# A change to a kernel

A Trainium2 kernel in raw Bass. Each change is traced through the code before it is run; then its result is given, and at the end why.

## The inputs

From the reference program:

~~~python
D_MODEL = 1024
BATCH = 1
SEQ = 1024
DEPTH = 1
DEC_BATCH = 8
DEC_SEQ = 1
PAST_LEN = 2048
PAGE_SIZE = 128
N_HEADS = 8
N_KV_HEADS = 2
GQA = N_HEADS // N_KV_HEADS
HEAD_DIM = 64
NSA_WIDTH = N_HEADS * HEAD_DIM
KV_WIDTH = 2 * N_KV_HEADS * HEAD_DIM
N_GATES = 3 * N_HEADS
CMP_LEN = 32
CMP_STRIDE = 16
CMP_RATIO = CMP_LEN // CMP_STRIDE
SEL_BLOCK = 64
N_SELECT = 16
WINDOW = 512
Q_BLOCK = 128
SSM_WIDTH = D_MODEL - NSA_WIDTH
SSM_GROUP = 16
SSM_GROUPS = SSM_WIDTH // SSM_GROUP
SSM_STATE = 64
MIX_WIDTH = NSA_WIDTH + SSM_WIDTH
IN_WIDTH = NSA_WIDTH + 3 * KV_WIDTH + N_GATES + SSM_WIDTH
D_FF = (D_MODEL * 11 // 4 + 127) // 128 * 128
CONV_W = 3
EPS = 1e-6
NEG = -1e30
BIG = 1e30
kernel_name = 'nsa_s5_hybrid_convffn_step'
~~~

The reference program's inputs, by name, type and shape:

~~~text
x_prompt: float32 [1, 1024, 1024]
x_sample: float32 [8, 1, 1024]
cache_kv_cmp: float32 [1, 160, 128, 2, 2, 64]
cache_kv_sel: float32 [1, 160, 128, 2, 2, 64]
cache_kv_win: float32 [1, 8, 512, 2, 2, 64]
state_ssm_re: float32 [1, 8, 32, 64]
state_ssm_im: float32 [1, 8, 32, 64]
state_ffn_conv: float32 [1, 8, 2, 5632]
page_table: int32 [8, 16]
norm_mix: float32 [1, 1024]
w_in: float32 [1, 1024, 1816]
pe_cmp: float32 [1, 2, 32, 64]
w_cmp: float32 [1, 2, 32, 64, 64]
ssm_a_re: float32 [1, 32, 64]
ssm_a_im: float32 [1, 32, 64]
ssm_log_dt: float32 [1, 32]
ssm_b_re: float32 [1, 32, 64, 16]
ssm_b_im: float32 [1, 32, 64, 16]
ssm_c_re: float32 [1, 32, 16, 64]
ssm_c_im: float32 [1, 32, 16, 64]
ssm_d: float32 [1, 512]
w_glu: float32 [1, 512, 1024]
b_glu: float32 [1, 1024]
w_out: float32 [1, 1024, 1024]
norm_ffn: float32 [1, 1024]
w_up: float32 [1, 1024, 5632]
conv_w: float32 [1, 3, 5632]
conv_b: float32 [1, 5632]
w_down: float32 [1, 2816, 1024]
norm_final: float32 [1024]
~~~

## The kernel

This version passes the check below. Parts that the changes do not touch are left out, as marked.

~~~python
import concourse.bass as bass
from concourse import mybir
F32 = mybir.dt.float32
F32R = mybir.dt.float32r
BF16 = mybir.dt.bfloat16
I32 = mybir.dt.int32
U32 = mybir.dt.uint32
ALU = mybir.AluOpType
ACT = mybir.ActivationFunctionType
AX = mybir.AxisListType
P = 128
D_MODEL = 1024
SEQ = 1024
# ... lines 14 to 18 left out
NH, NKV, HD = 8, 2, 64
GQA = NH // NKV
# ... lines 21 to 33 left out
WIN = 512
G, PS, GC = 32, 64, 16
# ... lines 36 to 39 left out
NF = DFF // P
SCALE = HD ** -0.5
# ... lines 42 to 50 left out
def plan(nc, k):
# ... lines 52 to 60 left out
    k.ones, o = at("ones", [P, P], F32, o)
# ... lines 62 to 79 left out
    k.qT, o = at("qT", [HD, NH, TOK], F32, o)
# ... lines 81 to 83 left out
def stage_load(nc, k):
# ... lines 85 to 96 left out
    with nc.Block() as block:
# ... lines 98 to 104 left out
        def _(pool):
            pool.memset(k.ident[:], 0.0).then_inc(const_made, 1)
            pool.memset(k.ones[:], 1.0)
# ... lines 108 to 121 left out
            pool.affine_select(out=k.seen_cmp[:], in_=k.ones[:, 0:64], compare_op=ALU.is_ge, fill=0.0,
                               base=-31, pattern=[[-SUB, 64]], channel_multiplier=1).then_inc(const_made, 1)
        @block.scalar
        def _(act):
            for n, v in enumerate((k.dram["norm_mix"][0], k.dram["norm_ffn"][0], k.dram["norm_final"], k.dram["b_glu"][0])):
# ... lines 127 to 130 left out
            for t in range(NT):
                act.wait_ge(xt_ready, 2 * t + 1)
                act.activation(k.xT[:, 0:4, t * P:t * P + P], k.ps[:, (2 * t) % 8, :].rearrange("p (a b) -> p a b", a=4),
                               ACT.Copy).then_inc(xt_act, 1)
            act.wait_ge(vt_ready, 1)
            act.activation(k.vcol[:], k.ps[:, 1, 0:32], ACT.Copy)
            act.activation(k.ccol[:], k.ps[:, 1, 32:32 + 8 * NF].rearrange("p (a b) -> p a b", a=4), ACT.Copy)
        @block.tensor
        def _(pe):
            pe.wait_ge(const_made, 3)
            for t in range(NT):
                if t % 4 == 0:
                    pe.wait_ge(x_loaded[t // 4], 16 if t == 0 else 32)
                for half in range(2):
                    if t >= 4:
                        pe.wait_ge(xt_act if half == 0 else xt_dve, t - 3)
                    for a in range(4):
                        mm = pe.transpose(k.ps[:, (2 * t + half) % 8, a * P:a * P + P],
                                          k.xtok[:, t, (4 * half + a) * P:(4 * half + a + 1) * P], k.ident[:])
# ... lines 150 to 169 left out
def stage_norm(nc, k, tag, dst, gain, tmp):
# ... lines 171 to 177 left out
    with nc.Block() as block:
# ... lines 179 to 187 left out
        def _(pe):
            for a in range(KD):
                pe.wait_ge(squared, a + 1)
                for c in range(3):
                    mm = pe.matmul(k.ps[:, c, 0:TG], k.ones[:], sq[:, a % 2, c * TG:c * TG + TG],
# ... lines 193 to 205 left out
def stage_project(nc, k):
# ... lines 207 to 220 left out
    k.stores.append(k.cmp_rows_stored)
# ... lines 222 to 225 left out
    with nc.Block() as block:
        @block.sync
        def _(sp):
# ... lines 229 to 236 left out
            for t in range(NT):
                sp.wait_ge(left_act, NQ + t + 1)
                sp.wait_ge(left_dve, NQ + t + 1)
                for n, out in enumerate(outs):
                    first = 0 if n < 2 else SEQ - WIN
                    if t * P >= first:
                        rows_to(out[0, 0, t * P - first:(t + 1) * P - first].rearrange("t a h d -> t (a h d)"),
# ... lines 244 to 246 left out
            for n, out in enumerate((k.dram["s_kv_cmp"], k.dram["s_kv_sel"], None)):
# ... lines 248 to 252 left out
        def _(pe):
            for j, (kind, t) in enumerate(JOBS):
# ... lines 255 to 258 left out
                if t == 0:
                    pe.wait_ge({"q": w_q, "kv": w_kv, "u": w_u}[kind], 16)
                for a in range(KD):
                    on = dict(start=(a == 0), stop=(a == KD - 1))
                    if kind == "q":
# ... lines 264 to 266 left out
                    elif kind == "kv":
# ... lines 268 to 277 left out
        def leave(eng, copy, half, left):
            for j, (kind, t) in enumerate(JOBS):
                bank = 4 * (j % 2)
                eng.wait_ge(projected, j + 1)
                if kind == "q":
                    ins = copy(k.qT[:, 2 * t + half].rearrange("p (c t) -> p c t", c=3),
                               k.ps[HD * half:HD * half + HD, bank:bank + 3, 0:TG])
                elif kind == "kv":
                    n = P if t < NT else NB
                    ins = copy(k.kv[0:n, t, half * KVH:(half + 1) * KVH], k.ps[0:n, bank + half, 0:KVH])
                else:
                    s = slice(half * SSMW // 2, (half + 1) * SSMW // 2)
                    src = k.ps[0:(P if t < CH else NB), bank + half, 0:256]
                    if t < CH:
                        ins = copy(k.U[:, half * G // 2:(half + 1) * G // 2, CH - 1 - t, :],
# ... lines 293 to 297 left out
        def _(act):
            leave(act, lambda o, i: act.activation(o, i, ACT.Copy), 0, left_act)
# ... lines 300 to 302 left out
    k.stores.append((rows_out, n_rows_out[0]))
# ... lines 304 to 310 left out
def stage_compress(nc, k):
# ... lines 312 to 338 left out
    with nc.Block() as block:
# ... lines 340 to 371 left out
        def _(pe):
            def turn(j, f, n):
# ... lines 374 to 388 left out
            for j in range(NB + 1):
# ... lines 390 to 394 left out
                for f in range(FILLS + 2):
                    F = FILLS * j + f
                    if f < FILLS:
# ... lines 398 to 400 left out
                        turn(j, f, n)
# ... lines 402 to 421 left out
        def _(act):
            def shift(j, n):
# ... lines 424 to 426 left out
                act.activation(k.late[:, j % 2, :, :, 0:n],
                               k.ps[HD:P, 4 + 2 * (j % 2):6 + 2 * (j % 2), 0:2 * P].rearrange("p h (x n) -> p h x n", x=2)[:, :, :, 0:n],
                               ACT.Copy).then_inc(shifted, 1)
            move(act, lambda o, i: act.activation(o, i, ACT.Copy), 0, moved_act, shift)
        @block.vector
        def _(dve):
# ... lines 433 to 440 left out
            def combine(j, n):
# ... lines 442 to 445 left out
                for c in range(4):
                    x, h = c // 2, c % 2
                    first = k.ps[0:HD, 4 + 2 * (j % 2) + h, x * P:x * P + n - 1]
                    last = k.late[:, j % 2, h, x, 1:n]
                    if j == 0:
                        for copy in range(2):
                            ins = dve.scalar_tensor_tensor(k.kcp[:, c, copy, 0:n - 1], first, k.cbias[:, x:x + 1], last,
                                                           ALU.add, ALU.add)
                    else:
                        ins = dve.scalar_tensor_tensor(k.kcs[HD * h:HD * h + HD, x, j - 1, 0:n - 1], first,
# ... lines 456 to 458 left out
def stage_prompt_compressed(nc, k):
# ... lines 460 to 467 left out
    scored = nc.alloc_semaphore("pc_scored")
# ... lines 469 to 477 left out
    with nc.Block() as block:
        @block.tensor
        def _(pe):
            for kvh in range(NKV):
                mm = pe.transpose(k.ps[:, 6, kvh * HD:kvh * HD + HD],
                                  k.kcp[:, NKV + kvh].rearrange("d c n -> d (c n)"), k.ident[0:HD, 0:HD])
            mm.then_inc(v_turned, 1)
            def scores(i):
# ... lines 486 to 488 left out
                for h in range(NH):
                    pe.matmul(k.ps[:, bank, h * 64:h * 64 + 64], k.identb[:], k.mask_cmp[:, i, :], start=True, stop=False)
                    mm = pe.matmul(k.ps[:, bank, h * 64:h * 64 + 64], k.qT[:, h, i * P:i * P + P],
                                   k.kcp[:, h // GQA, 0, :], start=False, stop=True)
                mm.then_inc(scored, 1)
            def values(i):
# ... lines 495 to 506 left out
                for h in range(NH):
                    half = slice(64 * (h % 2), 64 * (h % 2) + 64)
                    mm = pe.matmul(k.ps[:, 4 + 2 * (i % 2) + h % 2, h // 2 * HD:h // 2 * HD + HD], k.pcT[half, i % 2, h // 2, :],
                                   k.vcp[half, h // GQA, :], start=True, stop=True)
                mm.then_inc(valued, 1)
            scores(0)
            for i in range(NT):
                if i + 1 < NT:
                    scores(i + 1)
                values(i)
        @block.scalar
        def _(act):
            def keep(i):
                bank = 4 + 2 * (i % 2)
                act.activation(k.oacc[:, i].rearrange("p (a b d) -> p a b d", a=4, b=2),
                               k.ps[:, bank:bank + 2, 0:4 * HD].rearrange("p b (a d) -> p a b d", a=4),
                               ACT.Copy).then_inc(kept, 1)
            act.wait_ge(v_turned, 1)
            act.activation(k.vcp[:], k.ps[:, 6, 0:P].rearrange("p (h d) -> p h d", h=NKV), ACT.Copy).then_inc(v_turned, 1)
            act.activation(k.glog[:, 0:NT], k.kv[:, 0:NT, 3 * KVW:], ACT.Exp, scale=-1.0)
            act.activation(k.glog[0:NB, NT], k.kv[0:NB, NT, 3 * KVW:], ACT.Exp, scale=-1.0).then_inc(gated, 1)
            for i in range(NT):
                act.wait_ge(less_max, i + 1)
                if i >= 2:
                    act.wait_ge(turned, i - 1)
                act.activation(k.pc[:, i % 2], k.sc[:, i % 2], ACT.Exp, scale=SCALE).then_inc(powered, 1)
                if i >= 1:
                    act.wait_ge(valued, i)
                    keep(i - 1)
            act.wait_ge(valued, NT)
            keep(NT - 1)
        @block.vector
        def _(dve):
            link = Link(nc, dve, "pc_link")
            dve.wait_ge(gated, 1)
            link(dve.tensor_scalar(k.glog[:, 0:NT], k.glog[:, 0:NT], 1.0, None, ALU.add))
            link(dve.tensor_scalar(k.glog[0:NB, NT], k.glog[0:NB, NT], 1.0, None, ALU.add))
            dve.reciprocal(k.gates[:, 0:NT], k.glog[:, 0:NT])
            link(dve.reciprocal(k.gates[0:NB, NT], k.glog[0:NB, NT]))
            def less(i):
                dve.wait_ge(scored, i + 1)
                s = k.ps[:, i % 2, :].rearrange("p (h n) -> p h n", h=NH)
                link(dve.tensor_reduce(k.st[:, i, 0], s, AX.X, ALU.max))
                if i >= 2:
                    dve.wait_ge(powered, i - 1)
                dve.tensor_tensor(k.sc[:, i % 2], s, bc(k.st[:, i, 0], 2, 64), ALU.subtract).then_inc(less_max, 1)
            def weigh(i):
                dve.wait_ge(powered, i + 1)
                p = k.pc[:, i % 2]
                if i == 0:
                    link(dve.tensor_tensor(p, p, bc(k.seen_cmp[:], 1, NH), ALU.mult))
                link(dve.tensor_reduce(k.st[:, i, 1], p, AX.X, ALU.add))
                link(dve.tensor_scalar(k.st[:, i, 2], k.st[:, i, 1], 1e-30, None, ALU.max))
                link(dve.reciprocal(k.st[:, i, 3], k.st[:, i, 2]))
                link(dve.tensor_tensor(k.st[:, i, 1], k.st[:, i, 3], k.gates[:, i, 0::3], ALU.mult))
                dve.tensor_tensor(p, p, bc(k.st[:, i, 1], 2, 64), ALU.mult).then_inc(weighed, 1)
            def turn_out(i):
                dve.wait_ge(turned, i + 1)
                if i >= 2:
                    dve.wait_ge(valued, i - 1)
                dve.tensor_copy(k.pcT[:, i % 2], k.ps[:, 2 + i % 2, :].rearrange("p (a q) -> p a q", a=4)).then_inc(turned_out, 1)
            less(0)
            for i in range(NT):
                if i + 1 < NT:
                    less(i + 1)
                weigh(i)
                turn_out(i)
def stage_attend(nc, k):
    at = k.at
    k.kT, _ = at("kT", [P, 2, NKV, SEQ], F32R, k.off_mix)
    k.topT, _ = at("topT", [P, 2, 2 * GQA, P], F32R, k.off_q)
    k.q_up, o = at("q_up", [P, 2, GQA, P], F32R, k.off_att - 2112)
    k.q_rest, o = at("q_rest", [P, 2, GQA, P], F32R, o)
    k.v1, o = at("v1", [P, NT, 2, NKV, HD + 1], F32, o)
    k.prob_sel, o = at("prob_sel", [P, NT, GQA, P], F32, o)
    k.prob_win, o = at("prob_win", [P, WIN // P + 1, GQA, P], F32, o)
    k.k_up, _ = at("k_up", [P, 4, 4 * P], F32R, o - 8192)
    k.minus1, o = at("minus1", [P, P], F32R, o)
    k.top, o = at("top", [P, 2, 2, GQA], F32, o)
    k.norm, o = at("norm", [P, 2, 2, GQA], F32, o)
    k.part, o = at("part", [P, 2, GQA, HD], F32, o)
    probs = [k.prob_sel, k.prob_win]
    TOPT = slice(HD, HD + 2 * GQA)
    k_turned = nc.alloc_semaphore("k_turned")
# ... lines 591 to 598 stand in the diff
    powered = nc.alloc_semaphore("a_powered")
    valued = nc.alloc_semaphore("a_valued")
# ... lines 601 to 606 stand in the diff
        out = []
        for br, bl in enumerate(blocks_of(i)):
# ... lines 609 to 620 stand in the diff
                scores += 1
                while looks * n_scores < n_looks * scores:
                    ORDER.append(nxt[looks])
                    looks += 1
            if br == 0 and g:
                ORDER.append(("value", g - 1, 1))
        if g + 1 < len(GROUPS):
            ORDER.append(("turn", g + 1))
        ORDER.append(("value", g, 0))
    ORDER.append(("value", len(GROUPS) - 1, 1))
    SCORES = [step[1:] for step in ORDER if step[0] == "score"]
    VALUES = [step[1:] for step in ORDER if step[0] == "value"]
    LOOKS = [step for step in ORDER if step[0] in ("look", "turn")]
    looks_before = {step[1]: n for n, step in enumerate(LOOKS) if step[0] == "turn"}
    def scores_to(g, br):
        return max(n for n, s in enumerate(SCORES) if s[:2] == (g, br)) + 1
    def look_banks(n):
        return 2 * (n % 2)
    with nc.Block() as block:
        @block.tensor
        def _(pe):
            for c in range(4):
                src = KVW * (1 + c // 2)
                for a in range(4):
                    t = 4 * (c % 2) + a
                    mm = pe.transpose(k.ps[:, c, a * P:a * P + P], k.kv[:, t, src:src + P], k.ident[:])
                mm.then_inc(k_turned, 1)
            pe.wait_ge(k_split, 16)
            looks = scores = 0
            for kind, g, *rest in ORDER:
                i, kvh = GROUPS[g]
# ... lines 652 to 658 stand in the diff
                    masks = {i: k.mask_new, **({i - WIN // P: k.mask_old} if br else {})}
                    for h in range(nh):
                        col = h * 2 * 4 * P // nh
                        for b0, nb in runs(bl, masks):
                            for lo in range(b0, b0 + nb, 4):
                                n = min(4, b0 + nb - lo)
                                for p0, p1 in pieces(col + (lo - bl[0]) * P, n * P):
                                    out = k.ps[:, look_banks(looks) + p0 // 512, p0 % 512:p0 % 512 + p1 - p0]
                                    tok = (bl[0] * P) + p0 - col
                                    mm = pe.matmul(out, k.q_up[:, g % 2, h0 + h, :], k.kT[:, br, kvh, tok:tok + p1 - p0],
                                                   start=True, stop=b0 not in masks)
                                    if b0 in masks:
                                        mm = pe.matmul(out, k.identb[:], masks[b0][:], start=False, stop=True)
                    mm.then_inc(looked, 1)
                    looks += 1
                elif kind == "turn":
                    pe.wait_ge(reduced, looks)
                    pe.transpose(k.ps[0:2 * GQA, look_banks(looks), 0:P], k.top[:, g % 2].rearrange("p b h -> p (b h)"),
                                 k.ident[:]).then_inc(looked, 1)
                    looks += 1
                elif kind == "score":
                    br, b = rest
                    if scores >= 2:
                        pe.wait_ge(powered, scores - 1)
                    if br == 0 and b == 0:
                        pe.wait_ge(reduced, looks_before[g] + 1)
                    out = k.ps[:, 4 + scores % 2, :]
                    ks = k.kT[:, br, kvh, b * P:b * P + P]
                    mask = k.mask_old if b == i else k.mask_new if br and b == i - WIN // P else None
                    pe.matmul(out, ks, k.q_up[:, g % 2].rearrange("p h q -> p (h q)"), start=True, stop=False)
                    pe.matmul(out, ks, k.q_rest[:, g % 2].rearrange("p h q -> p (h q)"), start=False, stop=False)
                    if mask is not None:
                        pe.matmul(out, k.identb[:], bc(mask[:], 1, GQA), start=False, stop=False)
# ... lines 692 to 698 stand in the diff
                    if g:
                        pe.wait_ge(weighed, VALUES.index((g - 1, br)) + 1)
                    for h in range(GQA):
                        for b in bl:
                            mm = pe.matmul(k.ps[:, 6 + br, h * (HD + 1):(h + 1) * (HD + 1)], probs[br][:, b - bl[0], h, :],
                                           k.v1[:, b, br, kvh, :], start=(b == bl[0]), stop=(b == i))
                    mm.then_inc(valued, 1)
        @block.scalar
        def _(act):
            for c in range(4):
                act.wait_ge(k_turned, c + 1)
                act.activation(k.k_up[:, c], k.ps[:, c, :], ACT.Copy).then_inc(k_upper, 1)
                act.wait_ge(k_upper, c + 1)
# ... lines 712 to 720 stand in the diff
                act.activation(probs[br][:, b - first].rearrange("p h q -> p (h q)"), k.ps[:, 4 + n % 2, :], ACT.Exp,
# ... lines 722 to 739 stand in the diff
                dve.wait_ge(k_upper, c + 1)
                for kvh in range(NKV):
                    rows = slice(HD * kvh, HD * (kvh + 1))
                    dve.tensor_tensor(k.kT[HD:P, c // 2, kvh, 4 * P * (c % 2):4 * P * (c % 2 + 1)], k.ps[rows, c, :],
                                      k.k_up[rows, c].bitcast(F32), ALU.subtract).then_inc(k_split, 1)
            for br in range(2):
                v = KVW * (1 + br) + P
                dve.tensor_copy(k.v1[:, :, br, :, 0:HD], k.kv[:, 0:NT, v:v + P].rearrange("p t (h d) -> p t h d", h=NKV))
            dve.memset(k.topT[HD:P].bitcast(F32), 0.0)
            dve.memset(k.v1[:].rearrange("p t b h d -> p (t b h) d")[:, :, HD:HD + 1], 1.0).then_inc(v_set, 1)
            dve.wait_ge(v_set, 1)
# ... lines 751 to 757 stand in the diff
                    s = k.ps[:, look_banks(looks):look_banks(looks) + 2, :].rearrange("p a n -> p (a n)")
                    dve.tensor_reduce(k.top[:, g % 2, br, h0:h0 + nh], s.rearrange("p (h n) -> p h n", h=nh)[:, :, 0:w], AX.X, ALU.max
                                      ).then_inc(reduced, 1)
                    looks += 1
                elif kind == "turn":
                    dve.wait_ge(looked, looks + 1)
                    if g >= 2:
                        dve.wait_ge(scored, scores_to(g - 2, 1))
                    dve.tensor_tensor(k.topT[TOPT, g % 2], bc(k.ps[0:2 * GQA, look_banks(looks), 0:P], 1, 2 * GQA),
                                      bc(k.ident[0:2 * GQA, 0:2 * GQA], 2, P), ALU.mult).then_inc(reduced, 1)
                    looks += 1
                elif kind == "value":
                    br, = rest
                    dve.wait_ge(valued, values + 1)
                    o = k.ps[:, 6 + br, 0:GQA * (HD + 1)].rearrange("p (h d) -> p h d", h=GQA)
                    steps = 4 * values
                    dve.reciprocal(k.norm[:, br, 0], o[:, :, HD]).then_inc(added, 1)
                    dve.wait_ge(added, steps + 1)
                    gate = k.gates[:, i, 3 * GQA * kvh:3 * GQA * (kvh + 1)].rearrange("p (h z) -> p h z", z=3)[:, :, 1 + br]
                    dve.tensor_tensor(k.norm[:, br, 1], k.norm[:, br, 0], gate, ALU.mult).then_inc(added, 1)
                    dve.wait_ge(added, steps + 2)
                    dve.tensor_tensor(k.part[:, br], o[:, :, 0:HD], bc(k.norm[:, br, 1], 2, HD), ALU.mult).then_inc(weighed, 1)
                    dve.wait_ge(weighed, values + 1)
                    acc = k.oacc[:, i, GQA * HD * kvh:GQA * HD * (kvh + 1)].rearrange("p (h d) -> p h d", h=GQA)
                    dve.tensor_tensor(acc, k.part[:, br], acc, ALU.add).then_inc(added, 2)
                    dve.wait_ge(added, steps + 4)
                    values += 1
def runs(blocks, masks):
    out = []
    for b in blocks:
        if b not in masks and out and out[-1][0] not in masks:
            out[-1] = (out[-1][0], out[-1][1] + 1)
        else:
            out.append((b, 1))
    return out
def pieces(start, size):
    out, end = [], start + size
    while start < end:
        stop = min(end, (start // 512 + 1) * 512)
        out.append((start, stop))
        start = stop
    return out
def stage_turn_attention(nc, k):
    turned = nc.alloc_semaphore("t_turned")
    kept_act = nc.alloc_semaphore("t_kept_act")
    kept_dve = nc.alloc_semaphore("t_kept_dve")
    with nc.Block() as block:
        @block.tensor
        def _(pe):
            for i in range(NT):
                for a in range(4):
                    mm = pe.transpose(k.ps[:, i, a * P:a * P + P], k.oacc[:, i, a * P:a * P + P], k.ident[:])
                mm.then_inc(turned, 1)
        @block.scalar
        def _(act):
            for i in range(0, NT, 2):
                act.wait_ge(turned, i + 1)
                act.activation(k.mixT[:, 0:4, i * P:i * P + P], k.ps[:, i, :].rearrange("p (a q) -> p a q", a=4), ACT.Copy)
        @block.vector
        def _(dve):
            for i in range(1, NT, 2):
                dve.wait_ge(turned, i + 1)
                dve.tensor_copy(k.mixT[:, 0:4, i * P:i * P + P], k.ps[:, i, :].rearrange("p (a q) -> p a q", a=4))
class Steps:
    def __init__(self, nc, name, steps):
        self.sem, self.steps, self.base = nc.alloc_semaphore(name), steps, 0
    def mark(self, ins, step):
        ins.then_inc(self.sem, 1)
    def wait(self, eng, step):
        eng.wait_ge(self.sem, self.base + self.steps.index(step) + 1)
    def again(self):
        self.base += len(self.steps)
NH2 = NB // 2
R = NH2 * NH
SLOTS = SUB + WIN // P
def stage_sample_prepare(nc, k):
    at = k.at
    o = k.off_q + 33024 + NT * KVG * 4
    k.off_s1 = k.off_q + 0
    o = (k.off_att + 31) // 32 * 32
# ... lines 838 to 847 left out
    with nc.Block() as block:
# ... lines 849 to 876 left out
        def _(dve):
            dve.memset(k.qsm[:], 0.0).then_inc(zeroed, 1)
            dve.wait_ge(zeroed, 1)
            for kvh in range(NKV):
                hs = slice(kvh * GQA, (kvh + 1) * GQA)
                dve.tensor_copy(k.qsm[HD * kvh:HD * kvh + HD, :, hs], k.qT[:, hs, SEQ:TOK].rearrange("d h b -> d b h"))
            dve.wait_ge(kn_turned, 1)
            dve.tensor_copy(k.knT[:].rearrange("p a b -> p (a b)"), k.ps[:, 0, 0:2 * NB])
def stage_sample_attention(nc, k):
# ... lines 886 to 911 left out
    scored = nc.alloc_semaphore("s_scored")
# ... lines 913 to 921 left out
    with nc.Block() as block:
# ... lines 923 to 950 left out
        def _(pe):
            for n in range(2):
# ... lines 953 to 964 left out
                def score(F):
# ... lines 966 to 973 left out
                    mm.then_inc(scored, 1)
# ... lines 975 to 1033 left out
        def _(act):
            for n in range(2):
                for F in range(n * NH2 * FILLS, (n + 1) * NH2 * FILLS, 2):
                    act.wait_ge(turned, F + 1)
                    if F >= 4:
                        act.wait_ge(scored, F - 3)
                    act.activation(k.keyT[:, F % 4], k.ps[:, F % 4, :].rearrange("p (a q) -> p a q", a=4), ACT.Copy
                                   ).then_inc(moved_act, 1)
                vector.wait(act, "cmp max")
                scalar.mark(act.activation(k.pcs[:, 0, 0:NCMP], k.ps[0:R, 6, 0:NCMP], ACT.Exp, bias=k.ss[:, 0, 1:2], scale=SCALE,
                                           accum_out=k.ss[:, 0, 2:3]), "cmp exp")
                vector.wait(act, "sel max")
                scalar.mark(act.activation(k.sbuf[:, 0:PAST + 1], k.sbuf[:, 0:PAST + 1], ACT.Exp, bias=k.ss[:, 1, 1:2],
                                           scale=SCALE, accum_out=k.ss[:, 1, 2:3]), "sel exp")
                vector.wait(act, "win max")
                scalar.mark(act.activation(k.wbuf[:, 0:WIN + 1], k.wbuf[:, 0:WIN + 1], ACT.Exp, bias=k.ss[:, 2, 1:2],
                                           scale=SCALE, accum_out=k.ss[:, 2, 2:3]), "win exp")
# ... lines 1051 to 1055 left out
        def _(dve):
# ... lines 1057 to 1061 left out
            for n in range(2):
                def take(b):
                    dve.wait_ge(scored, FILLS * (b + 1))
                    dve.tensor_copy(k.sT[:, :, b % NH2 * NH:(b % NH2 + 1) * NH],
                                    k.ps[:, 4 + b % 2, 0:SLOTS * NH].rearrange("p (s h) -> p s h", h=NH)).then_inc(taken, 1)
                for F in range(n * NH2 * FILLS + (n * NH2 * FILLS + 1) % 2, (n + 1) * NH2 * FILLS, 2):
                    dve.wait_ge(turned, F + 1)
                    if F >= 4:
                        dve.wait_ge(scored, F - 3)
# ... lines 1071 to 1091 left out
                link(dve.tensor_reduce(k.scT[0:NCMP, 0:R // GQA], k.pcsT[0:NCMP, 0, :].rearrange("p (a g) -> p a g", g=GQA),
                                       AX.X, ALU.add))
                vector.mark(dve.tensor_copy(k.pcsT[0:NCMP, 2, :].rearrange("p (a g) -> p a g", g=GQA),
                                            bc(k.scT[0:NCMP, 0:R // GQA], 2, GQA)), "heads summed")
# ... lines 1096 to 1108 left out
                link(dve.tensor_scalar(k.imp[:, 3, 0:NSEL], k.imp[:, 3, 0:NSEL], 1.0, -NEG, ALU.subtract, ALU.mult))
# ... lines 1110 to 1118 left out
                for br, (buf, last, name) in enumerate(((k.sbuf, PAST, "sel"), (k.wbuf, WIN, "win"))):
# ... lines 1120 to 1129 left out
                for h in range(NH):
                    src = k.ps[HD * (h // GQA):HD * (h // GQA) + HD, 7, 64:64 + R].rearrange("d (b h) -> d b h", h=NH)[:, :, h]
# ... lines 1132 to 1137 left out
def cmul(link, dve, out, a, b, tmp, conj=False):
    link(dve.tensor_tensor(tmp[0], a[0], b[0], ALU.mult))
    link(dve.tensor_tensor(tmp[1], a[1], b[1], ALU.mult))
    link(dve.tensor_tensor(out[0], tmp[0], tmp[1], ALU.add if conj else ALU.subtract))
    link(dve.tensor_tensor(tmp[0], a[0], b[1], ALU.mult))
    link(dve.tensor_tensor(tmp[1], a[1], b[0], ALU.mult))
    link(dve.tensor_tensor(out[1], tmp[0], tmp[1], ALU.subtract if conj else ALU.add))
# ... lines 1145 to 1171 left out
def stage_ssm_parameters(nc, k):
# ... lines 1173 to 1193 left out
    with nc.Block() as block:
        @block.sync
        def _(sp):
# ... lines 1197 to 1199 left out
            for n, c in enumerate((k.dram["ssm_c_re"], k.dram["ssm_c_im"])):
                sp.dma_start(k.Cin[:, n], c[0].rearrange("g c p -> c g p")).then_inc(b_in, 16)
            for n, b in enumerate((k.dram["ssm_b_re"], k.dram["ssm_b_im"])):
                for g2 in range(2):
                    sp.dma_start(k.Bin[PS * g2:PS * g2 + PS, n], b[0, g2::2].rearrange("j p c -> p j c")).then_inc(b_in, 16)
            for n, h in enumerate((k.dram["state_ssm_re"], k.dram["state_ssm_im"])):
# ... lines 1206 to 1212 left out
        def _(act):
# ... lines 1214 to 1219 left out
            act.activation(k.PA[:, T1], k.PA[:, T2], ACT.Sin, scale=0.5).then_inc(sined, 1)
            act.wait_ge(formed, H_T)
            act.activation(k.h0[:].rearrange("p a b -> p (a b)"), k.ps[:, 7, 0:2 * P], ACT.Copy).then_inc(h_kept, 1)
            act.wait_ge(formed, B_T)
            for n in range(2):
                act.activation(k.BT[:, n].rearrange("p (x a) q -> p x (a q)", x=4), k.ps[:, 4 * n:4 * n + 4, :], ACT.Copy
                               ).then_inc(b_kept, 1)
            act.wait_ge(formed, KK_T)
            for g2 in range(2):
                act.activation(k.KK[:].rearrange("c (x a g) q -> c g x a q", x=4, g=2)[:, g2],
                               k.ps[0:GC, g2::2, :].rearrange("c x (a q) -> c x a q", a=4), ACT.Copy).then_inc(kk_kept, 1)
        @block.tensor
        def _(pe):
            pe.wait_ge(params, 1)
            for n, q in enumerate(SHORT):
# ... lines 1235 to 1255 left out
            for j in range(NJ):
                for g2 in range(2):
                    half = slice(PS * g2, PS * g2 + PS)
                    for n in range(2):
                        mm = pe.matmul(k.ps[0:GC, 2 * (j // 4) + g2, j % 4 * P:j % 4 * P + P], k.Bb[half, n, j],
                                       k.CW[half, n, j, 0:CH].rearrange("p s c -> p (s c)"), start=(n == 0), stop=(n == 1))
            mm.then_inc(formed, 1)
        @block.vector
        def _(dve):
# ... lines 1265 to 1284 left out
            link(dve.tensor_scalar(t(T0), t(T0), MAGIC, None, ALU.subtract))
# ... lines 1286 to 1298 left out
            link(dve.tensor_scalar(t(ZR), t(ABR), 1.0, None, ALU.subtract))
# ... lines 1300 to 1305 left out
            tt(T2, T0, T1, ALU.subtract)
# ... lines 1307 to 1324 left out
            for m in range(3):
                nxt = [k.ph[:, m % 2, n] for n in range(2)]
                cmul(link, dve, nxt, cur, cur, [B(7), B(8)])
                cur = nxt
# ... lines 1329 to 1349 left out
def stage_ssm_states(nc, k):
# ... lines 1351 to 1364 left out
    k.stores.append((ssm_out, 64))
    with nc.Block() as block:
# ... lines 1367 to 1404 left out
        def _(act):
            for x in range(8):
                act.wait_ge(uc_turned, x + 1)
                act.activation(k.uc[:, 4 * x:4 * x + 4, :].rearrange("p g n -> p (g n)"), k.ps[:, x, :], ACT.Copy).then_inc(uc_kept, 1)
            act.wait_ge(us_turned, 1)
            act.activation(k.usT[:].rearrange("c g b -> c (g b)"), k.ps[0:GC, 0, 0:G * NB], ACT.Copy).then_inc(us_kept, 1)
            act.wait_ge(ends_turned, 1)
            act.activation(k.ends[0:NJ, 1], k.ps[0:NJ, 1, 0:2 * P].rearrange("p (n q) -> p n q", n=2), ACT.Copy).then_inc(ends_kept, 1)
            act.wait_ge(ends_kept, 1)
            for n, out in enumerate((k.dram["p_ssm_re"], k.dram["p_ssm_im"])):
                act.dma_start(out[0, 0].rearrange("(j g) p -> j (g p)", g=2), k.ends[0:NJ, 1, n]).then_inc(ssm_out, 16)
            act.activation(k.ends[:, 2], k.ps[:, 2, 0:2 * P].rearrange("p (n q) -> p n q", n=2), ACT.Copy).then_inc(ends_kept, 1)
            act.wait_ge(ends_kept, 2)
            for n, out in enumerate((k.dram["s_ssm_re"], k.dram["s_ssm_im"])):
# ... lines 1419 to 1421 left out
        def _(dve):
# ... lines 1423 to 1428 left out
            for m in range(7):
# ... lines 1430 to 1432 left out
                nxt = [k.ph[:, (m + 1) % 2, n] for n in range(2)]
                cmul(link, dve, nxt, cur, cur, [k.PB[:, 7], k.PB[:, 8]])
                cur = nxt
# ... lines 1436 to 1447 left out
            link(dve.tensor_tensor(H[0], k.decay[:], H[0], ALU.subtract))
# ... lines 1449 to 1463 left out
def stage_ssm_outputs(nc, k):
# ... lines 1465 to 1479 left out
    with nc.Block() as block:
# ... lines 1481 to 1484 left out
        def _(pe):
            for x in range(4):
                for g2 in range(2):
                    for a in range(4):
                        j = 4 * x + a
                        half = slice(PS * g2, PS * g2 + PS)
                        out = k.ps[:, 2 * x + g2, a * P:a * P + P]
                        pe.matmul(out, k.uc[:, 2 * j + g2, :], k.TZ[:, 2 * j + g2, :], start=True, stop=False)
                        for n in range(2):
                            mm = pe.matmul(out, k.H[half, n, j, 0:NCH], k.CW[half, n, j, 1:].rearrange("p s c -> p (s c)"),
# ... lines 1495 to 1497 left out
            for g2 in range(2):
                for j in range(NJ):
                    half = slice(PS * g2, PS * g2 + PS)
                    out = k.ps[0:NB, g2, j * GC:j * GC + GC]
                    pe.matmul(out, k.usT[:, 2 * j + g2, :], k.K0[:, 2 * j + g2, :], start=True, stop=False)
                    for n in range(2):
                        mm = pe.matmul(out, k.h0[half, n, j::NJ], k.CW[half, n, j, 1], start=False, stop=(n == 1))
# ... lines 1505 to 1527 left out
        def _(act):
# ... lines 1529 to 1540 left out
            for t in range(0, CH, 2):
                act.wait_ge(g_turned, t + 1)
                act.activation(k.gT[:, :, t:SEQ:CH], k.ps[:, t, :].rearrange("p (a n) -> p a n", a=4), ACT.Copy).then_inc(g_act, 1)
# ... lines 1544 to 1603 left out
def stage_ffn_up(nc, k):
# ... lines 1605 to 1609 left out
    left = [nc.alloc_semaphore(f"u_left{n}") for n in range(2)]
# ... lines 1611 to 1616 left out
    k.stores.append((hist_out, 16))
    w_up = k.dram["w_up"][0].rearrange("(a p) (z f c) -> p a z f c", p=P, z=2, c=P)
    with nc.Block() as block:
# ... lines 1620 to 1648 left out
        def _(act):
# ... lines 1650 to 1652 left out
            for z in range(2):
                act.activation(k.histT[:, z * NF:(z + 1) * NF].rearrange("p f b r -> p (f b r)"), k.ps[:, 3 + 4 * z, 0:22 * 16], ACT.Copy
# ... lines 1655 to 1657 left out
            with act.Fori(0, NF // 2) as i:
                for u in range(2):
                    act.wait_ge(gated, i * 2 + (u + 1))
                    act.wait_ge(noted, i * 4 + (2 * u + 2))
                    for z in range(2):
                        act.wait_ge(product[z], i * 2 + (u + 1 + 2 * z))
                        src = k.ps[:, 4 * z:4 * z + 3, 0:TG]
                        act.activation(k.hu[:, z, 2:].rearrange("p (c t) -> p c t", c=3), src, ACT.Copy)
                        act.activation(k.cv[:, z].rearrange("p (c t) -> p c t", c=3), src, ACT.Identity,
                                       bias=k.ccol[:, 3, bass.ds(i * 2 + (u + z * NF), 1)],
                                       scale=k.ccol[:, 2, bass.ds(i * 2 + (u + z * NF), 1)]).then_inc(left[z], 1)
# ... lines 1669 to 1703 left out
def stage_ffn_down(nc, k):
# ... lines 1705 to 1711 left out
    k.stores.append((out, 32))
    NL = 2 * NF // 4
    with nc.Block() as block:
# ... lines 1715 to 1741 left out
        def _(act):
            for n in range(NL):
                act.wait_ge(turned, n + 1)
                act.activation(k.last_row[:, 4 * P * n:4 * P * (n + 1)], k.ps[0:NB + 2, 3 + 4 * (n % 2), :], ACT.Copy).then_inc(kept, 1)
# ... lines 1746 to 1756 left out
def stage_results(nc, k):
# ... lines 1758 to 1764 left out
    k.stores.append((out, 16 * (NT + 1)))
    with nc.Block() as block:
        @block.tensor
        def _(pe):
            for t in range(NT):
                for half in range(2):
                    if t >= 4:
                        pe.wait_ge(kept_dve if half else kept_act, t - 3)
                    for a in range(4):
                        mm = pe.transpose(k.ps[:, (2 * t + half) % 8, a * P:a * P + P], k.mixT[:, 4 * half + a, t * P:t * P + P], k.ident[:])
                    mm.then_inc(turned, 1)
            for half in range(2):
                pe.wait_ge(kept_dve if half else kept_act, 5)
                for a in range(4):
                    mm = pe.transpose(k.ps[0:NB, half, a * P:a * P + P], k.mixT[:, 4 * half + a, SEQ:TOK], k.ident[:])
                mm.then_inc(turned, 1)
        @block.scalar
        def _(act):
            for t in range(NT):
                act.wait_ge(turned, 2 * t + 1)
                act.activation(k.y_row[:, t, 0:512], k.ps[:, 2 * t % 8, :], ACT.Copy).then_inc(kept_act, 1)
            act.wait_ge(turned, 2 * NT + 1)
            act.activation(k.ys_row[:, 0:512], k.ps[0:NB, 0, :], ACT.Copy).then_inc(kept_act, 1)
# ... lines 1788 to 1803 left out
def build(nc, k, upto=99):
# ... lines 1805 to 1825 left out
    for n, s in enumerate(steps):
# ... lines 1827 to 1842 left out
def kernel(**inputs):
# ... lines 1844 to 1851 left out
    for name in INPUTS:
        a = _np.ascontiguousarray(inputs[name])
        arrays[f"in_{name}"] = a
        k.dram[name] = nc.dram_tensor(f"in_{name}", a.shape, _mybir.dt.from_np(a.dtype), kind="ExternalInput").ap()
    for name, shape in OUTPUTS.items():
        k.dram[name] = nc.dram_tensor(f"out_{name}", shape, _mybir.dt.float32, kind="ExternalOutput").ap()
# ... lines 1858 to 1860 left out
~~~

## The check

Each version is built for the chip and then run in the instruction-level simulator with its race detector on. The run must end, and the outputs must be finite and agree with the reference within bounds. A version can fail by a data race, a semaphore race, a deadlock, NaN or inf, wrong values, a read of memory that it has not written, or a refusal by the build. The simulator fills memory that was never written with NaN and refuses most reads of bytes that still belong to an earlier tile.

## Change 1, to the kernel above

~~~diff
--- before.py
+++ after.py
@@ -591,8 +591,9 @@
     k_upper = nc.alloc_semaphore("k_upper")
     k_split = nc.alloc_semaphore("k_split")
     v_set = nc.alloc_semaphore("v_set")
-    staged = nc.alloc_semaphore("q_staged")
-    q_link = nc.alloc_semaphore("q_link")
+    rest_low = nc.alloc_semaphore("q_rest_low")
+    rest_high = nc.alloc_semaphore("q_rest_high")
+    q_upper = nc.alloc_semaphore("q_upper")
     looked = nc.alloc_semaphore("a_looked")
     reduced = nc.alloc_semaphore("a_reduced")
     scored = nc.alloc_semaphore("a_scored")
@@ -601,6 +602,9 @@
     weighed = nc.alloc_semaphore("a_weighed")
     added = nc.alloc_semaphore("a_added")
     GROUPS = [(i, kvh) for i in range(NT) for kvh in range(NKV)]
+    def q_of(g):
+        i, kvh = GROUPS[g]
+        return k.qT[:, GQA * kvh:GQA * (kvh + 1), i * P:i * P + P]
     def blocks_of(i):
         return [list(range(i + 1)), list(range(max(0, i - WIN // P), i + 1))]
     def looks_of(i):
@@ -609,12 +613,14 @@
             n = 1 if len(bl) > 4 else 2 if len(bl) > 2 else 4
             out += [(br, h, n) for h in range(0, GQA, n)]
         return out
-    ORDER = [("look", 0, *s) for s in looks_of(0)] + [("turn", 0)]
+    ORDER = [("split", 0)] + [("look", 0, *s) for s in looks_of(0)] + [("turn", 0)]
     for g, (i, kvh) in enumerate(GROUPS):
         nxt = [("look", g + 1, *s) for s in looks_of(GROUPS[g + 1][0])] if g + 1 < len(GROUPS) else []
         both = blocks_of(i)
         n_scores, n_looks = len(both[0]) + len(both[1]), len(nxt)
         scores = looks = 0
+        if nxt:
+            ORDER.append(("split", g + 1))
         for br in range(2):
             for b in both[br]:
                 ORDER.append(("score", g, br, b))
@@ -652,7 +658,8 @@
                 if kind == "look":
                     br, h0, nh = rest
                     if h0 == 0 and br == 0:
-                        pe.wait_ge(staged, g + 1)
+                        pe.wait_ge(rest_low, g + 1)
+                        pe.wait_ge(rest_high, g + 1)
                     if looks >= 2:
                         pe.wait_ge(reduced, looks - 1)
                     bl = blocks_of(i)[br]
@@ -692,7 +699,7 @@
                     pe.matmul(out, k.minus1[HD:P, :], k.topT[HD:P, g % 2, GQA * br:GQA * (br + 1), :].rearrange("r h q -> r (h q)"),
                               start=False, stop=True).then_inc(scored, 1)
                     scores += 1
-                else:
+                elif kind == "value":
                     br, = rest
                     bl = blocks_of(i)[br]
                     pe.wait_ge(powered, scores_to(g, br))
@@ -712,9 +719,18 @@
                 for kvh in range(NKV):
                     act.activation(k.kT[0:HD, c // 2, kvh, 4 * P * (c % 2):4 * P * (c % 2 + 1)], k.k_up[HD * kvh:HD * (kvh + 1), c],
                                    ACT.Copy).then_inc(k_split, 1)
+            def upper(g):
+                if g >= 2:
+                    act.wait_ge(scored, scores_to(g - 2, 1))
+                for half in range(2):
+                    act.activation(k.q_up[HD * half:HD * half + HD, g % 2], q_of(g), ACT.Copy).then_inc(q_upper, 1)
+            act.activation(k.minus1[:], k.ones[:], ACT.Copy, scale=-1.0)
+            upper(0)
             act.wait_ge(k_split, 16)
             for n, (g, br, b) in enumerate(SCORES):
                 first = blocks_of(GROUPS[g][0])[br][0]
+                if br == 0 and b == first and g + 1 < len(GROUPS):
+                    upper(g + 1)
                 act.wait_ge(scored, n + 1)
                 if b == first and g:
                     act.wait_ge(valued, VALUES.index((g - 1, br)) + 1)
@@ -722,18 +738,12 @@
                                scale=SCALE).then_inc(powered, 1)
         @block.gpsimd
         def _(pool):
-            pool.tensor_scalar(k.minus1[:], k.ones[:], -1.0, None, ALU.mult)
-            for g, (i, kvh) in enumerate(GROUPS):
-                q = k.qT[:, GQA * kvh:GQA * (kvh + 1), i * P:i * P + P]
+            for g in range(len(GROUPS)):
+                pool.wait_ge(q_upper, 2 * g + 2)
                 if g >= 2:
                     pool.wait_ge(scored, scores_to(g - 2, 1))
-                pool.tensor_copy(k.q_up[0:HD, g % 2], q).then_inc(q_link, 1)
-                pool.wait_ge(q_link, 2 * g + 1)
-                up = k.q_up[0:HD, g % 2].bitcast(F32)
-                pool.tensor_copy(k.q_up[HD:P, g % 2], up)
-                pool.tensor_tensor(k.q_rest[0:HD, g % 2], q, up, ALU.subtract).then_inc(q_link, 1)
-                pool.wait_ge(q_link, 2 * g + 2)
-                pool.tensor_copy(k.q_rest[HD:P, g % 2], k.q_rest[0:HD, g % 2].bitcast(F32)).then_inc(staged, 1)
+                pool.tensor_tensor(k.q_rest[HD:P, g % 2], q_of(g), k.q_up[0:HD, g % 2].bitcast(F32), ALU.subtract
+                                   ).then_inc(rest_high, 1)
         @block.vector
         def _(dve):
             for c in range(4):
@@ -751,7 +761,11 @@
             looks = values = 0
             for kind, g, *rest in ORDER:
                 i, kvh = GROUPS[g]
-                if kind == "look":
+                if kind == "split":
+                    dve.wait_ge(q_upper, 2 * g + 2)
+                    dve.tensor_tensor(k.q_rest[0:HD, g % 2], q_of(g), k.q_up[0:HD, g % 2].bitcast(F32), ALU.subtract
+                                      ).then_inc(rest_low, 1)
+                elif kind == "look":
                     br, h0, nh = rest
                     w = len(blocks_of(i)[br]) * P
                     dve.wait_ge(looked, looks + 1)
~~~

### Trace

1. The diff, hunk by hunk.
 - Semaphores: `staged` and `q_link` go; `rest_low`, `rest_high` and `q_upper` come.
 - A helper `q_of(g)` gives the `qT` slice [64, 4, 128].
 - `ORDER` gains ("split", 0) at its head and ("split", g+1) at the start of each group g that has a successor.
 - PE: the first look of a group waits on `rest_low` and `rest_high` at g+1 instead of `staged`; the final `else` becomes `elif kind == "value"`.
 - ACT: writes `minus1` and `q_up` (both halves), by `upper(0)` before the `k_split` wait and by `upper(g+1)` before the first score of g.
 - Pool: keeps only `q_rest[HD:P]`, now a subtract.
 - DVE: writes `q_rest[0:HD]` in the "split" step.

2. Does the new kind disturb the counts? `LOOKS` keeps only "look" and "turn", `SCORES` only "score", `VALUES` only "value". `looks_before`, `scores_to` and `look_banks` therefore keep their numbers. On PE a "split" matches no branch because the last one is now `elif kind == "value"`. On DVE the chain is split, look, turn, value, and "score" matches none of them. The interleaving counters `scores` and `looks` are untouched by the append.

3. Operands. `q_up[HD*half:HD*half+HD, g%2]` is [64, 4, 128] and `q_of(g)` is [64, 4, 128]. GROUPS has 16 entries; g=0 gives heads 0:4, tokens 0:128; g=15 gives heads 4:8, tokens 896:1024, inside TOK. The half=1 activation reads partitions 0-63 and writes 64-127; starts 0 and 64 are quadrant boundaries. An ACT copy between different partition halves also stands in the `kT` lines. The DVE subtract has two SBUF inputs, both starting at partition 0, so the Trainium skill's Vector hang condition (two SBUF inputs in different start quadrants) is not met. The Pool subtract touches only SBUF, so the ban on PSUM does not apply.

4. Values. Before, `q_up` was q rounded to F32R, copied to both halves. Now ACT writes each half from q as F32R, the same conversion as `k_up` gets from ACT. `q_rest` low is q - up; `q_rest` high was a copy of the low half and is now the same subtract with the same inputs. With `kT[0:HD]` the upper part of k and `kT[HD:P]` its remainder, the products are unchanged. `minus1` becomes Copy with scale -1.0 on `ones`; the skill's ScalarE page gives func(scale * in + bias), so -1.0, exact. The bias is left at its default, as in the other Copy calls.

5. Who writes `minus1` before PE reads it? The `minus1` activation has no increment. It precedes `upper(0)` on ACT, which the Trainium skill calls strict FIFO. `upper(0)` raises `q_upper` to 2. DVE waits for 2 and raises `rest_low` to 1; PE waits for 1 before its first look, and the score reading `minus1` comes later. `minus1` starts where `k_up` ends (`o - 8192` up to `o`), so there is no overlap with `k_up` data still in use. The `gated` pair in the compressed stage orders an uncounted ACT write through its successor's increment likewise.

6. Is `q_up` fully written when used? `q_upper` has two increments per group, all from ACT: 2, 4, ..., 32. DVE and Pool wait for 2g+2: g=0 → 2, g=7 → 16, g=15 → 32. PE gets both halves transitively, since the DVE wait covers both activations. `rest_low` has only DVE increments and reaches 16; `rest_high` only Pool, 16. No wait can be met by a mixture of producers.

7. Is a `q_up` slot overwritten too soon? `upper(2)` is issued at the first score of group 1 and waits for `scored >= scores_to(0, 1)`. Group 0 has i=0: one block per branch, so two scores and the value is 2. PE's looks for group 0 precede those scores, and MATMULs complete in program order. DVE's split(0) and Pool's group 0 reads finished before PE passed `rest_low >= 1` and `rest_high >= 1`, which precede the scores. All three readers are closed. For g=15, `upper(15)` waits for group 13's last score, the same slot.

8. Is a `q_rest` slot overwritten too soon? Pool still waits for `scored` itself. DVE's split has only `q_upper >= 2g+2`. Does that protect PE's reads of g-2? `upper(g)` incremented after ACT had seen `scored >= scores_to(g-2, 1)`, so the order is transitive through ACT. DVE and Pool write disjoint partitions, 0-63 and 64-127.

9. Other bytes. `topT` sits at `off_q` under `qT`, but is written only at `[HD:P]`, while `qT` holds partitions 0-63. ACT writes `q_up` in the same stage where Pool wrote it first thing, before any wait, so an early start adds no exposure. `prob_win` shares bytes with `k_up`; its first write still follows `act.wait_ge(k_split, 16)`, and `upper(0)` in front of that wait touches `q_up` only.

10. Deadlock at the start. ACT finishes the four `k_up` chunks, writes `minus1`, then `upper(0)`, none needing DVE's split. DVE contributes its `k_split` increments before entering ORDER. split(0) waits for 2, available. Looks 0 and turn 0 run; split(1) waits for 4. ACT reaches `upper(1)` at n=0 after `k_split` 16, with no `scored` wait for g=1. PE's look of group 1 then gets `rest_low` 2.

11. Deadlock in the middle: can DVE sit in split(g+1) while ACT needs DVE? `upper(g+1)` comes after ACT's scores for g-1. Take g=8: ACT must have finished group 7, whose second branch waits for value (6,1). The order before split(9) ends with turn 8 and value (7,0). DVE has therefore already seen `valued` for (7,0), which PE issues after all group 7 scores and after value (6,1). The DVE result those needed, `weighed` for (5,1), lies behind too. So ACT finishes group 7 and reaches `upper(9)` without DVE. Its wait is for scores of group 7, already issued. Pool needs only `q_upper` and `scored`.

12. Deadlock at the end and on PE. In group 14, split(15) comes at the start; `upper(15)` is guarded by `g + 1 < len(GROUPS)`. In group 15 `nxt` is empty, so neither split nor `upper` appears. PE's look(g+1) follows split(g+1) in ORDER, and that split was shown to be free of PE's later work. ACT's `b == first` with br 0 means b=0, exactly one call per group.

13. Removed waits: both `q_link` waits ordered Pool's own reads after its writes. Pool now reads nothing it wrote; its input `q_up` comes from ACT under `q_upper`. DVE likewise reads no fresh result of its own in the split. The net semaphore growth is one; the total cannot be formed from the printed lines.

14. Weighing. The riskiest new access is DVE's write of `q_rest[0:HD, g % 2]`, having no `scored` wait of its own; `act.wait_ge(scored, scores_to(g - 2, 1))` inside `upper`, followed by DVE's wait on `q_upper` at 2g+2, closes it. The second risk, DVE blocking in split(g+1), closes by the position after value (g-1,0). The version is expected to pass, with slight doubt over the Copy with a scale and the unseen semaphore total.

Verdict before the run: it passes the check (chance of passing: 88 in 100).

### Result

The version passed the check.

## Why change 1 passed

A near version failed with a semaphore race:

~~~text
SemaphoreRace: PE (I-3070) waits for semaphore $149 q_staged >= 2, which can be met by Pool (I-5198) (incremented it to 1), Pool (I-5200) (incremented it to 2) and also by Pool (I-5198) (incremented it to 1), DVE (I-5263) (incremented it to 3): on hardware the wait may pass after either.
~~~

From that version to this one:

~~~diff
--- before.py
+++ after.py
@@ -592,5 +592,6 @@
     k_split = nc.alloc_semaphore("k_split")
     v_set = nc.alloc_semaphore("v_set")
-    staged = nc.alloc_semaphore("q_staged")
+    rest_low = nc.alloc_semaphore("q_rest_low")
+    rest_high = nc.alloc_semaphore("q_rest_high")
     q_upper = nc.alloc_semaphore("q_upper")
     looked = nc.alloc_semaphore("a_looked")
@@ -658,5 +659,6 @@
                     br, h0, nh = rest
                     if h0 == 0 and br == 0:
-                        pe.wait_ge(staged, 2 * g + 2)
+                        pe.wait_ge(rest_low, g + 1)
+                        pe.wait_ge(rest_high, g + 1)
                     if looks >= 2:
                         pe.wait_ge(reduced, looks - 1)
@@ -741,5 +743,6 @@
                 if g >= 2:
                     pool.wait_ge(scored, scores_to(g - 2, 1))
-                pool.tensor_tensor(k.q_rest[HD:P, g % 2], q_of(g), k.q_up[0:HD, g % 2].bitcast(F32), ALU.subtract).then_inc(staged, 1)
+                pool.tensor_tensor(k.q_rest[HD:P, g % 2], q_of(g), k.q_up[0:HD, g % 2].bitcast(F32), ALU.subtract
+                                   ).then_inc(rest_high, 1)
         @block.vector
         def _(dve):
@@ -762,5 +765,5 @@
                     dve.wait_ge(q_upper, 2 * g + 2)
                     dve.tensor_tensor(k.q_rest[0:HD, g % 2], q_of(g), k.q_up[0:HD, g % 2].bitcast(F32), ALU.subtract
-                                      ).then_inc(staged, 1)
+                                      ).then_inc(rest_low, 1)
                 elif kind == "look":
                     br, h0, nh = rest
~~~

The easiest place to break is PE's first look of a group, where PE waits directly for both halves of `q_rest`. Pool writes `q_rest[HD:P]`, DVE writes `q_rest[0:HD]`, and neither waits for the other. Here each writer has its own semaphore: `rest_high` gets one increment per group from Pool, `rest_low` one from DVE. `pe.wait_ge(rest_low, g + 1)` and `pe.wait_ge(rest_high, g + 1)` can therefore each be met only by the (g+1)-th increment of one engine.

The near version let both raise `staged` and had PE wait for `2 * g + 2`. At g=0 the wait is for 2. Pool needs only `q_upper >= 4` for its second subtract, and ACT's `upper(1)` does not wait for DVE's split(0). The message shows this: Pool (I-5198) to 1 and Pool (I-5200) to 2 meet the wait, while DVE (I-5263) brings 3. PE could then start its looks with the low half of group 0 unwritten. The looks read only `q_up`, and the first score also waits for `reduced` from DVE's turn, which follows split(0); the fault reported is the ambiguous wait itself, not a stale read.

The deciding rule is behind the message: an increment that a wait did not count, and that could stand in for one it counted, must be ordered after the wait or after the increments that the wait counted, and DVE's was ordered after neither. That the engines run independently and synchronize only through semaphores is in the Trainium skill, "Trainium Architecture — The Big Picture". The pass itself shows nothing about a chip, which is not run.

The trace in hindsight. Step 6 decided it: `rest_low` "has only DVE increments" and `rest_high` only Pool's, each reaching 16, so "no wait can be met by a mixture of producers". Steps 7 and 8 close slot reuse through `scored`; the recount gives `scores_to(0, 1)` = 2, and step 13's net growth of one semaphore (two removed, three added) holds. Steps 10 to 12 close the deadlock question. Step 9 takes the place of `qT` at `off_q` from left-out lines. The result settles the two doubts left in step 14 as far as build and simulator go: the Copy with scale -1.0 and the semaphore total.

To carry over. When a change splits one producer's work between two engines that do not wait for each other, check that each consumer wait is on a semaphore raised only by one engine's compute instructions, or that every increment it does not count is ordered after the wait or after those it counts, since a summed count can otherwise be met by the faster engine's next trip.
